# Tail of the kernel: final RMS norm and output store reworked across ScalarE, VectorE and GpSimd, with per-half waits in the expert combine

A Trainium2 kernel in raw Bass, reviewed for correctness before it was run.

## The reference

~~~python
import math
import jax, jax.numpy as jnp
from jax import lax
import numpy as np
D_MODEL = 1024
BATCH = 1
SEQ = 256
DEPTH = 2
GRID_W = 64
CTX_LEN = 256
EPS = 1e-6
N_BRANCH = 4
BRANCH_W = 512
POOL_GROUPS = 4
POOL_GC = BRANCH_W // POOL_GROUPS
POOL_WINDOWS = (2, 4, 8, 16)
DIFF_HEADS = 4
DIFF_DH = 64
DIFF_DV = BRANCH_W // DIFF_HEADS
DIFF_QBLOCK = 128
ROPE_BASE = 10000.0
SGU_GROUPS = 4
SGU_GC = BRANCH_W // SGU_GROUPS
SGU_CHUNK = 128
NA_HEADS = 8
NA_DH = BRANCH_W // NA_HEADS
NA_WIN_R = 8
NA_WIN_C = 16
N_EXPERTS = 16
EC_CAPACITY = 2
D_EXPERT = 1024
COL_SIZES = (
    DIFF_HEADS * 2 * DIFF_DH,
    BRANCH_W,
    BRANCH_W,
    BRANCH_W,
    DIFF_HEADS * 2 * DIFF_DH,
    BRANCH_W,
    BRANCH_W,
    BRANCH_W,
    BRANCH_W,
    N_BRANCH * D_MODEL,
)
KV_COLS = sum(COL_SIZES[:4])
IN_COLS = sum(COL_SIZES)
kernel_name = "hybrid_gated_branch_dit_block"
def rmsnorm(x, g):
    xf = x.astype(jnp.float32)
    y = xf * lax.rsqrt(jnp.mean(xf * xf, axis=-1, keepdims=True) + EPS)
    return y.astype(x.dtype) * g
def layernorm(x, g):
    xf = x.astype(jnp.float32)
    xc = xf - jnp.mean(xf, axis=-1, keepdims=True)
    y = xc * lax.rsqrt(jnp.mean(xc * xc, axis=-1, keepdims=True) + EPS)
    return y.astype(x.dtype) * g
def modulate(h, shift, scale):
    return h * (1 + scale) + shift
def split_cols(z, sizes):
    offs = np.cumsum(sizes)[:-1]
    return jnp.split(z, [int(o) for o in offs], axis=-1)
def rope_tables(T):
    t = jnp.arange(T)
    row = (t // GRID_W).astype(jnp.float32)
    col = (t % GRID_W).astype(jnp.float32)
    nf = DIFF_DH // 4
    inv = ROPE_BASE ** (-jnp.arange(nf, dtype=jnp.float32) / nf)
    ar = row[:, None] * inv
    ac = col[:, None] * inv
    return (jnp.cos(ar), jnp.sin(ar), jnp.cos(ac), jnp.sin(ac))
def rotate(x, cos, sin):
    x1, x2 = jnp.split(x, 2, axis=-1)
    return jnp.concatenate([x1 * cos - x2 * sin, x1 * sin + x2 * cos], axis=-1).astype(x.dtype)
def rope2d(x, tabs):
    cr, sr, cc, sc = [a[None, :, None, None, :] for a in tabs]
    xr, xcol = jnp.split(x, 2, axis=-1)
    return jnp.concatenate([rotate(xr, cr, sr), rotate(xcol, cc, sc)], axis=-1)
def pool_mixer(z, w_pool, scale):
    B, T, _ = z.shape
    zf = z.reshape(B, T, POOL_GROUPS, POOL_GC).astype(jnp.float32)
    cs = jnp.concatenate([jnp.zeros((B, 1, POOL_GROUPS, POOL_GC), jnp.float32),
                          jnp.cumsum(zf, axis=1)], axis=1)
    t = jnp.arange(T)
    means = []
    for g, w in enumerate(POOL_WINDOWS):
        lo = jnp.clip(t - w // 2, 0, T)
        hi = jnp.clip(t + w // 2, 0, T)
        cnt = (hi - lo).astype(jnp.float32)[None, :, None]
        means.append((cs[:, hi, g] - cs[:, lo, g]) / cnt)
    pooled = jnp.stack(means, axis=2)
    d = (pooled - zf).astype(z.dtype)
    y = jnp.einsum('btgc,gce->btge', d, w_pool)
    return y.reshape(B, T, BRANCH_W) * scale
def compute_lambda(lam_p, lam_init):
    lp = lam_p.astype(jnp.float32)
    return jnp.exp(jnp.sum(lp[0] * lp[1])) - jnp.exp(jnp.sum(lp[2] * lp[3])) + lam_init
def diff_attend(q, k, v, lam, lam_init, g):
    s = jnp.einsum('bqhmd,bkhmd->bhmqk', q, k).astype(jnp.float32) * (DIFF_DH ** -0.5)
    p = jax.nn.softmax(s, axis=-1)
    a = (p[:, :, 0] - lam * p[:, :, 1]).astype(v.dtype)
    o = jnp.einsum('bhqk,bkhe->bqhe', a, v)
    o = rmsnorm(o, g) * (1.0 - lam_init)
    return o.reshape(o.shape[0], o.shape[1], BRANCH_W)
def diff_latent(q, k, v, lam, lam_init, g):
    B, T = q.shape[0], q.shape[1]
    nb = T // DIFF_QBLOCK
    qb = jnp.moveaxis(q.reshape(B, nb, DIFF_QBLOCK, DIFF_HEADS, 2, DIFF_DH), 1, 0)
    ob = lax.map(lambda qi: diff_attend(qi, k, v, lam, lam_init, g), qb)
    return jnp.moveaxis(ob, 0, 1).reshape(B, T, BRANCH_W)
def dense_attend(q, k, v, heads, dh):
    B, Q, _ = q.shape
    K = k.shape[1]
    qh = q.reshape(B, Q, heads, dh)
    kh = k.reshape(B, K, heads, dh)
    vh = v.reshape(B, K, heads, dh)
    s = jnp.einsum('bqhd,bkhd->bhqk', qh, kh).astype(jnp.float32) * (dh ** -0.5)
    p = jax.nn.softmax(s, axis=-1).astype(v.dtype)
    return jnp.einsum('bhqk,bkhd->bqhd', p, vh).reshape(B, Q, heads * dh)
def na_latent(q, k, v, k_ctx, v_ctx, rpb):
    B, T, _ = q.shape
    rows = T // GRID_W
    kr = min(NA_WIN_R, rows)
    grid = lambda a: a.reshape(B, rows, GRID_W, NA_HEADS, NA_DH)
    qg, kg, vg = grid(q), grid(k), grid(v)
    kc = k_ctx.reshape(B, -1, NA_HEADS, NA_DH)
    vc = v_ctx.reshape(B, -1, NA_HEADS, NA_DH)
    cols = np.arange(GRID_W)
    col_start = np.clip(cols - NA_WIN_C // 2, 0, GRID_W - NA_WIN_C)
    col_idx = col_start[:, None] + np.arange(NA_WIN_C)[None, :]
    dc_idx = col_idx - cols[:, None] + (NA_WIN_C - 1)
    nloc = kr * NA_WIN_C
    scale = NA_DH ** -0.5
    def row_fn(args):
        r, q_row = args
        r0 = jnp.clip(r - kr // 2, 0, rows - kr)
        kwin = lax.dynamic_slice_in_dim(kg, r0, kr, axis=1)[:, :, col_idx]
        vwin = lax.dynamic_slice_in_dim(vg, r0, kr, axis=1)[:, :, col_idx]
        dr_idx = r0 + jnp.arange(kr) - r + (NA_WIN_R - 1)
        bias = rpb[:, dr_idx][:, :, dc_idx].transpose(0, 2, 1, 3)
        s_loc = jnp.einsum('bqhd,biqjhd->bhqij', q_row, kwin).astype(jnp.float32) * scale \
            + bias.astype(jnp.float32)[None]
        s_ctx = jnp.einsum('bqhd,bkhd->bhqk', q_row, kc).astype(jnp.float32) * scale
        s = jnp.concatenate([s_loc.reshape(B, NA_HEADS, GRID_W, nloc), s_ctx], axis=-1)
        p = jax.nn.softmax(s, axis=-1).astype(v.dtype)
        p_loc = p[..., :nloc].reshape(B, NA_HEADS, GRID_W, kr, NA_WIN_C)
        p_ctx = p[..., nloc:]
        return jnp.einsum('bhqij,biqjhd->bqhd', p_loc, vwin) + jnp.einsum('bhqk,bkhd->bqhd', p_ctx, vc)
    out = lax.map(row_fn, (jnp.arange(rows), jnp.moveaxis(qg, 1, 0)))
    return jnp.moveaxis(out, 0, 1).reshape(B, T, BRANCH_W)
def sgu_mixer(u, v, g, w_s, b):
    B, T, _ = u.shape
    n = T // SGU_CHUNK
    u = jax.nn.gelu(u)
    v = layernorm(jax.nn.gelu(v), g)
    vr = v.reshape(B, n, SGU_CHUNK, SGU_GROUPS, SGU_GC)
    f = jnp.einsum('gpq,bnqgc->bnpgc', w_s, vr) + b.T[None, None, :, :, None]
    return u * f.reshape(B, T, BRANCH_W)
def merge(branches, gates, w_br, w_out):
    B, T, _ = gates.shape
    br = jnp.stack(branches, axis=2)
    proj = jnp.einsum('btie,ied->btid', br, w_br)
    gsig = jax.nn.sigmoid(gates.reshape(B, T, N_BRANCH, D_MODEL))
    return jnp.sum(gsig * proj, axis=2) @ w_out
def token_mixer(hx, hc, tabs, p, lam, lam_init, with_ctx_out):
    B, T, _ = hx.shape
    w_in = p['w_in']
    dk, dv, nk, nv, dq, nq, pz, su, sv, gz = split_cols(hx @ w_in, COL_SIZES)
    dk_c, dv_c, nk_c, nv_c = split_cols(hc @ w_in[:, :KV_COLS], COL_SIZES[:4])
    dshape = lambda a: a.reshape(a.shape[0], a.shape[1], DIFF_HEADS, 2, DIFF_DH)
    vshape = lambda a: a.reshape(a.shape[0], a.shape[1], DIFF_HEADS, DIFF_DV)
    k_all = jnp.concatenate([dshape(dk_c), rope2d(dshape(dk), tabs)], axis=1)
    v_all = jnp.concatenate([vshape(dv_c), vshape(dv)], axis=1)
    diff_x = diff_latent(rope2d(dshape(dq), tabs), k_all, v_all, lam, lam_init, p['diff_subln_g'])
    na_x = na_latent(nq, nk, nv, nk_c, nv_c, p['na_rpb'])
    pool_x = pool_mixer(pz, p['pool_w'], p['pool_scale'])
    sgu_x = sgu_mixer(su, sv, p['sgu_norm_g'], p['sgu_w'], p['sgu_b'])
    out_x = merge([pool_x, diff_x, sgu_x, na_x], gz, p['w_br'], p['w_out'])
    if not with_ctx_out:
        return out_x, None
    dq_c, nq_c, pz_c, su_c, sv_c, gz_c = split_cols(hc @ w_in[:, KV_COLS:], COL_SIZES[4:])
    diff_c = diff_attend(dshape(dq_c), dshape(dk_c), vshape(dv_c), lam, lam_init, p['diff_subln_g'])
    na_c = dense_attend(nq_c, nk_c, nv_c, NA_HEADS, NA_DH)
    pool_c = pool_mixer(pz_c, p['pool_w'], p['pool_scale'])
    sgu_c = sgu_mixer(su_c, sv_c, p['sgu_norm_g'], p['sgu_w'], p['sgu_b'])
    out_c = merge([pool_c, diff_c, sgu_c, na_c], gz_c, p['w_br'], p['w_out'])
    return out_x, out_c
def ec_moe(h, router_w, w1, w3, w2):
    B, T, D = h.shape
    cap = EC_CAPACITY * T // N_EXPERTS
    aff = jax.nn.softmax((h @ router_w).astype(jnp.float32), axis=-1)
    gate, idx = lax.top_k(jnp.swapaxes(aff, 1, 2), cap)
    xs = jax.vmap(lambda hb, ib: hb[ib])(h, idx)
    hid = jax.nn.silu(jnp.einsum('becd,edf->becf', xs, w1)) * jnp.einsum('becd,edf->becf', xs, w3)
    y = jnp.einsum('becf,efd->becd', hid, w2) * gate[..., None].astype(h.dtype)
    return jax.vmap(lambda ib, yb: jnp.zeros((T, D), h.dtype).at[ib.reshape(-1)].add(yb.reshape(-1, D)))(idx, y)
def setup_inputs(seed: int = 0) -> dict:
    key = jax.random.key(seed)
    ks = jax.random.split(key, 24)
    nrm = lambda k, shape, s: jax.random.normal(k, shape, jnp.float32) * s
    D, L, E, F = D_MODEL, DEPTH, N_EXPERTS, D_EXPERT
    return {
        'x': nrm(ks[0], (BATCH, SEQ, D), 1.0),
        'c': nrm(ks[1], (BATCH, D), 1.0),
        'ctx': nrm(ks[2], (BATCH, CTX_LEN, D), 1.0),
        'c_ctx': nrm(ks[3], (D,), 1.0),
        'w_mod': nrm(ks[4], (L, D, 6 * D), 0.5 * D ** -0.5),
        'b_mod': nrm(ks[5], (L, 6 * D), 0.02),
        'norm1_g': 1.0 + nrm(ks[6], (L, D), 0.02),
        'norm2_g': 1.0 + nrm(ks[7], (L, D), 0.02),
        'w_in': nrm(ks[8], (L, D, IN_COLS), D ** -0.5),
        'pool_w': nrm(ks[9], (L, POOL_GROUPS, POOL_GC, POOL_GC), POOL_GC ** -0.5),
        'pool_scale': 1.0 + nrm(ks[10], (L, BRANCH_W), 0.1),
        'diff_lambda': nrm(ks[11], (L, 4, DIFF_DH), 0.1),
        'diff_subln_g': 1.0 + nrm(ks[12], (L, DIFF_DV), 0.02),
        'sgu_norm_g': 1.0 + nrm(ks[13], (L, BRANCH_W), 0.02),
        'sgu_w': nrm(ks[14], (L, SGU_GROUPS, SGU_CHUNK, SGU_CHUNK), SGU_CHUNK ** -0.5),
        'sgu_b': 1.0 + nrm(ks[15], (L, SGU_GROUPS, SGU_CHUNK), 0.1),
        'na_rpb': nrm(ks[16], (L, NA_HEADS, 2 * NA_WIN_R - 1, 2 * NA_WIN_C - 1), 0.1),
        'w_br': nrm(ks[17], (L, N_BRANCH, BRANCH_W, D), BRANCH_W ** -0.5),
        'w_out': nrm(ks[18], (L, D, D), D ** -0.5),
        'router_w': nrm(ks[19], (L, D, E), D ** -0.5),
        'moe_w1': nrm(ks[20], (L, E, D, F), D ** -0.5),
        'moe_w3': nrm(ks[21], (L, E, D, F), D ** -0.5),
        'moe_w2': nrm(ks[22], (L, E, F, D), F ** -0.5),
        'final_g': 1.0 + nrm(ks[23], (D,), 0.02),
    }
def reference(x, c, ctx, c_ctx, w_mod, b_mod, norm1_g, norm2_g, w_in, pool_w, pool_scale,
              diff_lambda, diff_subln_g, sgu_norm_g, sgu_w, sgu_b, na_rpb, w_br, w_out,
              router_w, moe_w1, moe_w3, moe_w2, final_g):
    T = x.shape[1]
    tabs = rope_tables(T)
    silu_c = jax.nn.silu(c)
    silu_cc = jax.nn.silu(c_ctx)
    x_lat, x_ctx = x, ctx
    for l in range(DEPTH):
        last = l == DEPTH - 1
        lam_init = 0.8 - 0.6 * math.exp(-0.3 * l)
        p = {'w_in': w_in[l], 'pool_w': pool_w[l], 'pool_scale': pool_scale[l],
             'diff_subln_g': diff_subln_g[l], 'sgu_norm_g': sgu_norm_g[l], 'sgu_w': sgu_w[l],
             'sgu_b': sgu_b[l], 'na_rpb': na_rpb[l], 'w_br': w_br[l], 'w_out': w_out[l]}
        lam = compute_lambda(diff_lambda[l], lam_init)
        sh1, sc1, g1, sh2, sc2, g2 = jnp.split(silu_c @ w_mod[l] + b_mod[l], 6, axis=-1)
        csh1, csc1, cg1, csh2, csc2, cg2 = jnp.split(silu_cc @ w_mod[l] + b_mod[l], 6, axis=-1)
        hx = modulate(rmsnorm(x_lat, norm1_g[l]), sh1[:, None], sc1[:, None])
        hc = modulate(rmsnorm(x_ctx, norm1_g[l]), csh1, csc1)
        mix_x, mix_c = token_mixer(hx, hc, tabs, p, lam, lam_init, not last)
        x_lat = x_lat + g1[:, None] * mix_x
        hx2 = modulate(rmsnorm(x_lat, norm2_g[l]), sh2[:, None], sc2[:, None])
        x_lat = x_lat + g2[:, None] * ec_moe(hx2, router_w[l], moe_w1[l], moe_w3[l], moe_w2[l])
        if not last:
            x_ctx = x_ctx + cg1 * mix_c
            hc2 = modulate(rmsnorm(x_ctx, norm2_g[l]), csh2, csc2)
            x_ctx = x_ctx + cg2 * ec_moe(hc2, router_w[l], moe_w1[l], moe_w3[l], moe_w2[l])
    return rmsnorm(x_lat, final_g)
_drawn_inputs = setup_inputs
def setup_inputs(seed=0):
    import zlib
    import numpy as np
    out = dict(_drawn_inputs(seed))
    spreads = {}
    factors = {'norm1_g': 5.33,
     'norm2_g': 5.848,
     'diff_lambda': 3.451,
     'diff_subln_g': 8.0,
     'sgu_norm_g': 8.0,
     'sgu_b': 3.22,
     'na_rpb': 8.0,
     'final_g': 2.908}
    for name, (base, spread) in spreads.items():
        noise = np.random.default_rng([zlib.crc32(name.encode()), seed]).standard_normal(out[name].shape)
        drawn = base * np.exp(spread * noise) if base else spread * noise
        out[name] = __import__('jax').numpy.asarray(drawn.astype(out[name].dtype))
    for name, factor in factors.items():
        out[name] = (out[name] * factor).astype(out[name].dtype)
    return out
~~~

## The kernel before

This version passed the check below.

Parts that the change does not touch are left out, as marked.

~~~python
import math
from contextlib import ExitStack
import numpy as np
import concourse.bass as bass
from concourse import mybir
D = 1024
T = 256
L = 2
GRID_W = 64
NBR = 4
E = 16
CAP = 2 * T // E
NA_C = 16
RPB_R, RPB_C = 15, 31
POOL_W = (2, 4, 8, 16)
EPS = 1e-6
KD = D // 128
MQ = 256
PQ = D // MQ
NEG = -1.0e30
NSLOT = 6
ESLOT = 12
EXTRA = NSLOT // 2
GROUPS = [("su", "f", 3584), ("sv", "t", 4096), ("pz", "f", 3072), ("dk", "f", 0), ("dv", "t", 512),
          ("nk", "f", 1024), ("nv", "t", 1536), ("dq", "f", 2048), ("nq", "f", 2560)]
KV = ("dk", "dv", "nk", "nv")
GATE_COL = 4608
AUX = ("rope", "f", "pool")
POOL_AFTER = (("dq", 2), ("dq", 3), ("nq", 0), ("nq", 1))
NW = 4 * len(GROUPS)
NC_ALL = NW + NBR * KD + KD
MERGE_ORDER = (0, 2, 1, 3)
C_ID, C_FLIP, C_PERM = 0, 128, 256
C_COS, C_SIN = 384, 640
C_TRI, C_ONE = 896, 1024
C_IOTA, C_MASK = 1152, 1184
C_SELC, C_SELR, C_SELY = 1248, 1250, 1506
C_CNT = 1634
C_ALL = C_CNT + 4 * 16
P_POOLW, P_SGUW, P_RW, P_SGUB, P_LAM = 0, 512, 1024, 1152, 1664
RW_COLS = KD * E + 128 - E
P_PSC, P_SUBG, P_SGUG = 1920, 1924, 1925
P_ALL = 1929
S_N1, S_N2, S_C, S_B = 0, 16, 32, 48
S_ALL = S_B + 4 * KD * L
# ... lines 46 to 169 left out
def build(nc, A, out):
    f32, f32r = mybir.dt.float32, mybir.dt.float32r
    ACT = mybir.ActivationFunctionType
    ALU = mybir.AluOpType
    AX = mybir.AxisListType
    ds = bass.ds
    ctx = ExitStack()
    with ctx:
        def sb(name, shape, dt=f32, where=ctx):
            return where.enter_context(nc.sbuf_tensor(name, shape, dt))
        def signal(name, *per_layer):
            return Signal(ctx.enter_context(nc.semaphore(name)), list(per_layer))
        def counter(name):
            return ctx.enter_context(nc.semaphore(name))
# ... lines 184 to 212 left out
        PS = ctx.enter_context(nc.psum_tensor("PS", [128, 8, 512], f32))
# ... lines 214 to 248 left out
        top = unit_of(6)[0:32, 768:800]
        fin_out = unit_of(0, 1)
        fin_gain = unit_of(1)[:, 0:D]
        ident = cst[:, C_ID:C_ID + 128]
        cosT, sinT = cst[:, C_COS:C_COS + T], cst[:, C_SIN:C_SIN + T]
        iota1 = cst[:, C_IOTA:C_IOTA + CAP]
        ss, ms, rstd = small[:, 0:4], small[:, 4:8], small[:, 8:12]
        half = small[:, 12:16]
        nmx = small[:, 16:20].rearrange("p (a b) -> p a b", a=2)
# ... lines 258 to 272 left out
        NT = [2 * streams(l) for l in range(L)]
        norms = [(0, 0, 2), (0, 1, streams(0)), (1, 0, 2), (1, 1, streams(1)), (2, 0, 1)]
        loaded = [counter(f"slot_loaded{i}") for i in range(NSLOT)]
        e_loaded = [counter(f"expert_loaded{i}") for i in range(ESLOT)]
        e_freed = [counter(f"expert_freed{i}") for i in range(ESLOT)]
        extra_loaded = [counter(f"extra_loaded{i}") for i in range(EXTRA)]
        extra_used = counter("extra_used")
        consts_loaded = counter("consts_loaded")
        x_loaded = counter("x_loaded")
        par_loaded = counter("par_loaded")
        bias_loaded = counter("bias_loaded")
        bias_masked = signal("bias_masked", 1, 1)
        half_ready = counter("half_ready")
        cond_ready = counter("cond_ready")
        MOD0 = 2 * PQ
        MODS = [len(mod_steps(l)[0]) + len(mod_steps(l)[1]) for l in range(L)]
        MS = [MOD0 + MODS[0], MODS[1]]
        mod_half = signal("mod_half", *MS)
        mod_sum = signal("mod_sum", *MS)
        mod_part = signal("mod_part", *MS)
        mod_cols = signal("mod_cols", 3, 1)
        mod_ready = signal("mod_ready", 3, 1)
        MODULATED = [(0, 1), (0, 2), (0, 3), (1, 1)]
        NGB = [PQ * streams(l) + PQ for l in range(L)]
        gate_bc = signal("gate_bc", *NGB)
        gate_rows = signal("gate_rows", *NGB)
        NN = [2 * n for _, _, n in norms]
        sq_done = signal("sq_done", *NN)
        rstd_done = signal("rstd_done", *[n for _, _, n in norms])
        xn_ready = signal("xn_ready", *NN)
        xt_ready = signal("xt_ready", *[4 * n for _, _, n in norms[:4]])
        tmp_act = signal("tmp_act", *[2 * n for _, _, n in norms[:4]])
        tmp_dve = signal("tmp_dve", *[2 * n for _, _, n in norms[:4]])
        h_hi = signal("h_hi", *[4 * n for _, _, n in norms[:4]])
        h_lo = signal("h_lo", *[4 * n for _, _, n in norms[:4]])
        w_hi = signal("w_hi", NC_ALL, NC_ALL)
        w_lo = signal("w_lo", NC_ALL, NC_ALL)
        chunk_sum = signal("chunk_sum", NC_ALL, NC_ALL)
        rw_hi = signal("rw_hi", 1, 1)
        rw_lo = signal("rw_lo", 1, 1)
        WU = [w_units(l) for l in range(L)]
        aux_sum = signal("aux_sum", *[sum(u["kind"] in AUX for u in us) for us, _ in WU])
        tile_sum = signal("tile_sum", *[max(u.get("sums", 0) for u in us) for us, _ in WU])
        w_act = signal("w_act", *[n["act"] for _, n in WU])
        w_dve = signal("w_dve", *[n["dve"] for _, n in WU])
        dve_step = counter("dve_step")
        pool_step = counter("pool_step")
        lam_prod = signal("lam_prod", 1, 1)
        lam_exp = signal("lam_exp", 1, 1)
# ... lines 322 to 326 left out
        BL = [attention_blocks(l) for l in range(L)]
        NB = [len(b) for b in BL]
        TU = [tr_units(l) for l in range(L)]
# ... lines 330 to 337 left out
        NG = [n // 4 for n in NB]
# ... lines 339 to 342 left out
        NM = NBR * KD
# ... lines 344 to 347 left out
        HALF = NM // 2
# ... lines 349 to 353 left out
        m_lo = signal("m_lo", KD, KD)
        x_back = counter("x_back")
        mix_sum = signal("mix_sum", *[2 * n for n in NT])
        mix_gated = signal("mix_gated", *[2 * n for n in NT])
# ... lines 358 to 370 left out
        GE = [128 // (CAP * streams(l)) for l in range(L)]
        NP = [E // g for g in GE]
        def packs(name, n0, n1):
            return signal(name, n0 * NP[0], n1 * NP[1])
        sel_ready = packs("sel_ready", 2, 1)
        selg_ready = packs("selg_ready", 2, 1)
# ... lines 377 to 380 left out
        xs_mul = packs("xs_mul", 4, 2)
        xs_ready = packs("xs_ready", 4, 2)
        combT_made = packs("combT_made", 1, 1)
        combT_ready = packs("combT_ready", 1, 1)
        h1_sum = packs("h1_sum", 1, 1)
        h3_sum = packs("h3_sum", 1, 1)
        sil_ready = packs("sil_ready", 2, 2)
        hid_ready = packs("hid_ready", 2, 2)
        hidT_made = packs("hidT_made", 2, 2)
        hidT_act = packs("hidT_act", 1, 1)
        hidT_dve = packs("hidT_dve", 1, 1)
        y_sum = packs("y_sum", 1, 1)
        y_ready = packs("y_ready", 2, 2)
        comb_sum = packs("comb_sum", 2 * NT[0], 2 * NT[1])
        comb_x = packs("comb_x", 2 * NT[0], 2 * NT[1])
        fin_ready = counter("fin_ready")
        out_stored = counter("out_stored")
        e_uses = [len(range(s, 12 * E - EXTRA, ESLOT)) for s in range(ESLOT)]
        def e_place(n, first):
            if first and ESLOT <= n < ESLOT + EXTRA:
                return n - ESLOT, None, None
            if not first or n >= ESLOT:
                n -= EXTRA
            return None, n % ESLOT, n // ESLOT
        MERGE = [merge_steps(l) for l in range(L)]
        items, item_at = [], {}
        def item(kind, l, idx, release):
            item_at[kind, l, idx] = (len(items) % NSLOT, len(items) // NSLOT)
            items.append((kind, l, idx, release))
        def branch_items(n):
            if n < HALF - 1:
# ... lines 412 to 458 left out
        def _(sync):
# ... lines 460 to 465 left out
            def load_items(lo, hi):
                for n in range(lo, hi):
                    kind, l, idx, _ = items[n]
                    if n >= NSLOT:
                        sync.wait_ge(*items[n - NSLOT][3])
                    dst = ring[:, n % NSLOT, :]
                    if kind == "mod":
# ... lines 473 to 494 left out
                    else:
                        src = w_out_v[l, idx - NW - NM]
                    sync.dma_start(dst, src).then_inc(loaded[n % NSLOT], 16)
            sync.dma_start(stay[:, :], A["stay"]).then_inc(consts_loaded, 16)
            sync.dma_start(cst[:, :], A["cst"]).then_inc(consts_loaded, 16)
            sync.dma_start(bm[:, :, :], A["b_mod"].rearrange("l (a b) -> a l b", b=MQ)).then_inc(consts_loaded, 16)
            load_items(0, 4)
            sync.dma_start(x[:, 0:2, :], A["x"].rearrange("o (m p) d -> p (o m) d", p=128)).then_inc(x_loaded, 16)
            sync.dma_start(x[:, 2:4, :], A["ctx"].rearrange("o (m p) d -> p (o m) d", p=128)).then_inc(x_loaded, 16)
            at_item = 4
            for l in range(L):
# ... lines 506 to 508 left out
                G = GE[l]
                def load_pack(i, first):
                    n = 0
                    for w in experts:
                        for j in range(4):
                            for g in range(G):
                                src = w[l, ds(i * (G * 4) + (g * 4 + j), 1), :, :].rearrange("k p n -> p (k n)")
                                extra, s, turn = e_place(n, first)
                                if extra is not None:
                                    if extra == 0:
                                        for m in range(end - NSLOT, end):
                                            sync.wait_ge(*items[m][3])
                                    sync.dma_start(xspace[extra], src)\
                                        .then_inc(extra_loaded[extra], 16)
                                else:
                                    sync.wait_ge(e_freed[s], i * G + (l * (e_uses[s] + 1) + 1 + turn))
                                    sync.dma_start(espace[s], src)\
                                        .then_inc(e_loaded[s], 16)
                                n += 1
                load_pack(0, True)
                with sync.Fori(1, NP[l]) as i:
                    load_pack(i, False)
                sync.wait_ge(extra_used, EXTRA * (l + 1))
            sync.wait_ge(e_freed[1], L * (e_uses[1] + 1))
            sync.dma_start(fin_gain, A["final_g"]).then_inc(consts_loaded, 16)
            out_v = out.rearrange("o (m p) d -> p (o m) d", p=128)
            for m in range(2):
                sync.wait_ge(fin_ready, m + 1)
                sync.dma_start(out_v[:, m, :], fin_out[:, m * D:(m + 1) * D]).then_inc(out_stored, 16)
            sync.wait_ge(out_stored, 32)
        @block.tensor
        def _(pe):
            def mm(o, a, b, first, last):
                return nc.tensor.matmul(o, a, b, start=first, stop=last)
            def take(key):
                slot, use = item_at[key]
                pe.wait_ge(loaded[slot], 16 * (use + 1))
                return ring[:, slot, :]
            def three(o, wh, wl, ah, al, first, last, weights_move):
                if weights_move:
                    mm(o, ah, wh, first, False)
                    mm(o, ah, wl, False, False)
                    return mm(o, al, wh, False, last)
# ... lines 552 to 626 left out
            for l in range(L):
                NS = streams(l)
# ... lines 629 to 865 left out
                G, R = GE[l], CAP * NS
                W = G * CAP
# ... lines 868 to 900 left out
                def expert(i, first, w):
# ... lines 902 to 904 left out
                    for j in range(4):
                        for g in range(G):
                            extra, s, turn_ = e_place(n + g, first)
                            if extra is not None:
                                pe.wait_ge(extra_loaded[extra], 16 * (l + 1))
                            else:
                                pe.wait_ge(e_loaded[s], i * (16 * G) + 16 * (l * e_uses[s] + turn_ + 1))
                        for kk in range(2):
                            k = 2 * j + kk
                            for h in range(2):
                                for g in range(G):
                                    extra, s, _ = e_place(n + g, first)
                                    space = espace[s] if extra is None else xspace[extra]
                                    ins = nc.tensor.matmul(
                                        PS[g * R:(g + 1) * R, bank + h, :], src[:, k, g * R:(g + 1) * R],
                                        space[:, kk * D + h * 512:kk * D + (h + 1) * 512],
                                        start=(k == 0), stop=(k == KD - 1), tile_position=(0, g * R))
                                    if kk == 1 and h == 1 and not (j == 3 and g == G - 1):
                                        ins.then_inc(e_freed[s] if extra is None else extra_used, 1)
                        n += G
                    ins.then_inc(done_.sem, 1)
                    when(done_, 1, 1, i)
                    pe.sem_inc(e_freed[e_place(n - 1, first)[1]], 1)
                def combine(i):
                    when(combT_ready, 1, 1, i)
                    when(y_ready, 2, 2, i)
                    for c in range(2 * NT[l]):
                        m, h = c // 2, c % 2
                        if c >= 2:
                            when(comb_x, 2 * NT[l], c - 1, i)
                        mm(PS[:, 6 + c % 2, :], combT[:, m, :], ysb[:, h * 512:(h + 1) * 512], True, True)\
                            .then_inc(comb_sum.sem, 1)
                def pack(i, first, last):
                    when(xs_ready, 2 * NS, 2 * NS, i)
                    expert(i, first, 0)
                    if not first:
                        combine(i - 1)
                    expert(i, first, 1)
                    if not first:
                        when(comb_x, 2 * NT[l], 2 * NT[l], i - 1)
                    if not last:
                        gather(i + 1)
                    turn_hidden(i)
                    if not last:
# ... lines 949 to 955 left out
                pack(0, True, False)
                with pe.Fori(1, NP[l] - 1) as i:
                    pack(i, False, False)
                pack(NP[l] - 1, False, True)
                combine(NP[l] - 1)
                pe.wait_ge(*comb_x.at(l, 2 * NT[l] * NP[l]))
        @block.scalar
        def _(act):
# ... lines 964 to 967 left out
            def high(l, j):
# ... lines 969 to 972 left out
                if j >= 2:
                    act.wait_ge(*chunk_sum.at(l, j - 1))
                nc.scalar.activation(wr[:, j % 2, 0, :], ring[:, slot, :], ACT.Copy).then_inc(w_hi.sem, 1)
            def squares(nn, n_streams, written=None):
                for m in range(2 * n_streams):
                    if written is not None:
                        sig, layer, before = written
                        act.wait_ge(*sig.at(layer, before + 2 * m + 2))
                    nc.scalar.activation(sil if nn % 2 == 0 else sq_junk, x[:, m, :], ACT.Square, accum_out=ss[:, m:m + 1])\
                        .then_inc(sq_done.sem, 1)
                    act.wait_ge(*sq_done.at(nn, m + 1))
            def modulate(nn, norm, n_streams):
                act.wait_ge(*mod_ready.at(*MODULATED[nn]))
# ... lines 986 to 1012 left out
            for l in range(L):
                NS = streams(l)
# ... lines 1015 to 1019 left out
                act.wait_ge(par_loaded, 16 * (l + 1))
                nc.scalar.activation(rwr[:, 0, :], par[:, P_RW:P_RW + RW_COLS], ACT.Copy).then_inc(rw_hi.sem, 1)
                act.wait_ge(*lam_prod.at(l, 1))
                nc.scalar.activation(lam[:, 2:4], lam[:, 0:2], ACT.Exp).then_inc(lam_exp.sem, 1)
                units, counts = WU[l]
                n_aux = 0
                for u in units:
# ... lines 1027 to 1032 left out
                    if u["kind"] == "pool":
                        g = u["g"]
                        act.wait_ge(*aux_sum.at(l, n_aux))
                        nc.scalar.activation(region["pz"][:, g, 0:tok], bank[:, 0:tok], ACT.Copy,
                                             scale=par[:, P_PSC + g:P_PSC + g + 1]).then_inc(w_act.sem, 1)
                        continue
                    if u["kind"] == "tile":
# ... lines 1040 to 1050 left out
                    elif u["name"] == "dq":
                        nc.scalar.activation(o, bank[:, 0:w], ACT.Copy, scale=0.125).then_inc(w_act.sem, 1)
                    else:
                        nc.scalar.activation(o, bank[:, 0:w], ACT.Copy).then_inc(w_act.sem, 1)
                blocks, nb = BL[l], NB[l]
                tr, tr_n = TU[l]
                def attention(i_):
                    for u in tr:
                        if u["slot"] == i_ and u["kind"] == "o":
# ... lines 1060 to 1063 left out
                            if kind == "diff":
                                act.wait_ge(*lam_ready.at(l, 1))
                                nc.scalar.activation(dst, src, ACT.Copy, scale=subg).then_inc(at_act.sem, 1)
                            else:
                                nc.scalar.activation(dst, src[:, :, ::-1],
                                                     ACT.Copy).then_inc(at_act.sem, 1)
                    if i_ < nb:
                        kind, s, qt, h = blocks[i_]
# ... lines 1072 to 1081 left out
                    for u in tr:
                        if u["slot"] == i_ and u["by"] == "act" and u["kind"] == "p":
# ... lines 1084 to 1089 left out
                            nc.scalar.activation(at[:, u["t"] % 2, 0:nkt * 128], PS[:, 2 + u["t"] % 2, 0:nkt * 128],
                                                 ACT.Copy).then_inc(at_act.sem, 1)
                    g = (i_ - 5) // 4
                    if (i_ - 5) % 4 == 0 and 0 <= g < NG[l] and blocks[4 * g][0] == "diff":
# ... lines 1094 to 1113 left out
                def projection_high(n):
# ... lines 1115 to 1118 left out
                    if n >= HALF + 2:
                        act.wait_ge(*projs.at(l, n - 1))
                    nc.scalar.activation(wbr[:, n % 2, 0, :], ring[:, slot, 0:512], ACT.Copy).then_inc(wbr_hi.sem, 1)
                for u in MERGE[l]:
                    n = u["n"]
# ... lines 1124 to 1127 left out
                    for what, arg in unit_events(u):
                        if what == "att":
                            attention(arg)
                        elif what == "gates" and arg == 1:
                            act.wait_ge(*chunk_sum.at(l, NW + n + 1))
                            if n >= 2:
                                act.wait_ge(*merged.at(l, n - 1))
                            nc.scalar.activation(sgt[:, n % 2, 0:tok], PS[:, 5, 0:tok], ACT.Tanh, scale=0.5)\
                                .then_inc(sigs.sem, 1)
                            high(l, NW + n + 2)
# ... lines 1138 to 1144 left out
                for k in range(KD):
# ... lines 1146 to 1148 left out
                    act.wait_ge(*chunk_sum.at(l, NW + NM))
                    nc.scalar.activation(hTr[:, 0, k, 0:tok], mT[l][:, k, :], ACT.Copy, scale=0.5).then_inc(m_hi.sem, 1)
                if l == 0:
                    act.wait_ge(*m_lo.at(l, KD))
# ... lines 1153 to 1158 left out
                act.wait_ge(*logitsT.at(l, 1))
                nc.scalar.activation(work[0:E, 8, 0:tok], PS[0:E, 0, 0:tok], ACT.Copy).then_inc(logits_copied.sem, 1)
                act.wait_ge(*r_max.at(l, 1))
                for m in range(NT[l]):
# ... lines 1163 to 1167 left out
                def token_copy(i):
                    when(gathered, 2, 1, i)
                    nc.scalar.activation(toks[:, 0:512], PS[:, 6, :], ACT.Copy).then_inc(tok_act.sem, 1)
                def pack(i, last):
                    when(h1_sum, 1, 1, i)
                    for h in range(2):
                        nc.scalar.activation(sil[:, h * 512:(h + 1) * 512], PS[:, h, :], ACT.Silu)\
                            .then_inc(sil_ready.sem, 1)
                    if not last:
                        when(hid_ready, 2, 2, i)
                        token_copy(i + 1)
                    when(hidT_made, 2, 1, i)
                    nc.scalar.activation(hidT[:, 0:4, :].rearrange("p a b -> p (a b)"), PS[:, 0, :], ACT.Copy)\
                        .then_inc(hidT_act.sem, 1)
                    when(combT_made, 1, 1, i)
                    nc.scalar.activation(combT[:, 0:NT[l], :].rearrange("p a b -> p (a b)"), PS[:, 6, 0:NT[l] * 128],
                                         ACT.Copy).then_inc(combT_ready.sem, 1)
                token_copy(0)
                with act.Fori(0, NP[l] - 1) as i:
                    pack(i, False)
                pack(NP[l] - 1, True)
            squares(4, 1, (comb_x, L - 1, 2 * NT[L - 1] * (NP[L - 1] - 1)))
        @block.gpsimd
        def _(pool):
            steps = [0]
            def step(ins):
                steps[0] += 1
                ins.then_inc(pool_step, 1)
                pool.wait_ge(pool_step, steps[0])
            rpb_v = A["na_rpb"]
            def load_bias(l):
                for h in range(8):
                    for r in range(2):
                        start = ((l * 8 + h) * RPB_R + (RPB_R // 2 - 3)) * RPB_C + RPB_C * r + RPB_C // 2 - 63
                        src = bass.AP(tensor=rpb_v.tensor, offset=rpb_v.offset + start,
                                      ap=[[1, 64], [RPB_C, 6], [1, GRID_W]])
                        pool.dma_start(nab[64 * r:64 * r + 64, h, :].rearrange("p (i c) -> p i c", i=6), src)\
                            .then_inc(bias_loaded, 16)
            def inverse_root(sq, mean, root, n, scale, ready):
                step(pool.tensor_scalar(mean[:, 0:n], sq, scale, EPS, ALU.mult, ALU.add))
                pool.tensor_tensor(root[:, 0:n], mean[:, 0:n], half[:, 0:n], ALU.pow).then_inc(ready, 1)
            def norm_roots(nn, n_streams):
                for s in range(n_streams):
                    pool.wait_ge(*sq_done.at(nn, 2 * s + 2))
                    c = slice(2 * s, 2 * s + 2)
                    inverse_root(ss[:, c], ms[:, c], rstd[:, c], 2, 1.0 / D, rstd_done.sem)
            pool.memset(cond[:, :, :], 0.0).then_inc(cond_ready, 1)
            pool.memset(half, -0.5).then_inc(half_ready, 1)
            pool.wait_ge(half_ready, 1)
            for l in range(L):
                NS = streams(l)
# ... lines 1219 to 1221 left out
                pool.dma_start(par[:, :], A["par"][l]).then_inc(par_loaded, 16)
                norm_roots(2 * l, 2)
                if l == 0:
                    pool.wait_ge(*mod_ready.at(0, 1))
                load_bias(l)
                pool.wait_ge(*v_stats.at(l, 1))
                inverse_root(vmv[:, 0:2 * NS, 1], vms, vrstd, 2 * NS, 1.0, v_rstd.sem)
                n = last_of(WU[l][0], "pz", "w")
                pool.wait_ge(*w_act.at(l, n["act"]))
                pool.wait_ge(*w_dve.at(l, n["dve"]))
                pool.wait_ge(consts_loaded, 48)
                PW = T + 16
                za, zb = (work[:, 2 * i_:2 * i_ + 2, :].rearrange("p a b -> p (a b)")[:, 0:2 * PW].rearrange(
                    "p (s t) -> p s t", s=2) for i_ in (0, 1))
                for g, w in enumerate(POOL_W):
                    z = region["pz"][:, g, 0:tok].rearrange("p (s t) -> p s t", s=NS)
                    step(pool.memset(za[:, 0:NS, 0:8], 0.0))
                    step(pool.memset(za[:, 0:NS, T + 8:PW], 0.0))
                    step(pool.tensor_copy(za[:, 0:NS, 8:8 + T], z))
                    cur, nxt, n, span = za, zb, PW, 1
                    while span < w:
                        n -= span
                        step(pool.tensor_tensor(nxt[:, 0:NS, 0:n], cur[:, 0:NS, 0:n], cur[:, 0:NS, span:span + n],
                                                ALU.add))
                        cur, nxt, span = nxt, cur, 2 * span
                    c0 = 8 - w // 2
                    step(pool.tensor_scalar(nxt[:, 0:NS, 8:T - 8], cur[:, 0:NS, c0 + 8:c0 + T - 8], 1.0 / w, None, ALU.mult))
                    for e in range(2):
                        cnt = cst[:, C_CNT + g * 16 + 8 * e:C_CNT + g * 16 + 8 * e + 8].unsqueeze(1).broadcast_to([128, NS, 8])
                        o = e * (T - 8)
                        step(pool.tensor_tensor(nxt[:, 0:NS, o:o + 8], cur[:, 0:NS, c0 + o:c0 + o + 8], cnt, ALU.mult))
                    pool.tensor_tensor(z, nxt[:, 0:NS, 0:T], z, ALU.subtract).then_inc(pooled.sem, 1)
                    pool.wait_ge(*pooled.at(l, g + 1))
                pool.wait_ge(bias_loaded, 16 * 16 * (l + 1))
                tb = nab[:, :, :].rearrange("p h (i c) -> p (h i) c", c=GRID_W)
                pool.tensor_tensor(tb, tb, cst[:, C_MASK:C_MASK + GRID_W].unsqueeze(1).broadcast_to([128, 48, GRID_W]),
                                   ALU.add).then_inc(bias_masked.sem, 1)
                for g in range(NG[l] // 2):
                    pool.wait_ge(*o_ss.at(l, g + 1))
                    inverse_root(oss[:, 0:4], oms, orstd, 4, 1.0 / 128, o_rstd.sem)
                norm_roots(2 * l + 1, NS)
            norm_roots(4, 1)
        @block.vector
        def _(dve):
            steps = [0]
            def step(ins):
                steps[0] += 1
                ins.then_inc(dve_step, 1)
                dve.wait_ge(dve_step, steps[0])
            def low(l, j):
                if j >= NC_ALL:
                    return
                slot, _ = item_at["chunk", l, j]
                dve.wait_ge(*w_hi.at(l, j + 1))
                nc.vector.tensor_tensor(wr[:, j % 2, 1, :], ring[:, slot, :], wr[:, j % 2, 0, :].bitcast(f32),
                                        ALU.subtract).then_inc(w_lo.sem, 1)
            def mod_out(l, n):
                dve.wait_ge(*mod_sum.at(l, n + 1))
                nc.vector.tensor_copy(modp[:, n % 2, :], PS[:, mod_bank(l, n), 0:MQ]).then_inc(mod_part.sem, 1)
            def mod_columns(l, ml, norm, sec):
                dve.wait_ge(*mod_cols.at(l, sec))
                cols = PS[:, 7, 256 + 32 * norm:288 + 32 * norm].rearrange("p (a k s) -> p a s k", a=2, s=2)
                g0 = (S_N1 if norm == 0 else S_N2) + KD * ml
                shift, scale = (stay[:, b:b + KD].unsqueeze(1).broadcast_to([128, 2, KD])
                                for b in (S_B + KD * (4 * ml + 2 * norm), S_B + KD * (4 * ml + 2 * norm + 1)))
                step(nc.vector.scalar_tensor_tensor(out=modA[:, norm, :, :], in0=cols[:, 1, :, :], scalar=1.0, in1=scale,
                                                    op0=ALU.add, op1=ALU.add))
                for s in range(2):
                    step(nc.vector.tensor_tensor(modA[:, norm, s, :], modA[:, norm, s, :], stay[:, g0:g0 + KD], ALU.mult))
                nc.vector.tensor_tensor(modB[:, norm, :, :], cols[:, 0, :, :], shift, ALU.add).then_inc(mod_ready.sem, 1)
            def normalise(nn, s):
                dve.wait_ge(*rstd_done.at(nn, s + 1))
                for m in range(2 * s, 2 * s + 2):
                    nc.vector.tensor_scalar(xn[:, m, :], x[:, m, :], rstd[:, m:m + 1], None, ALU.mult)\
                        .then_inc(xn_ready.sem, 1)
            def modulate(nn, norm, n_streams):
# ... lines 1298 to 1330 left out
            for l in range(L):
                NS = streams(l)
# ... lines 1333 to 1355 left out
                for u in units:
# ... lines 1357 to 1359 left out
                    if u.get("by") == "dve":
# ... lines 1361 to 1382 left out
                        else:
# ... lines 1384 to 1393 left out
                            elif u["name"] == "dq":
                                nc.vector.tensor_scalar(o, bank[:, 0:w], 0.125, None, ALU.mult).then_inc(w_dve.sem, 1)
                            else:
                                nc.vector.tensor_copy(o, bank[:, 0:w]).then_inc(w_dve.sem, 1)
# ... lines 1398 to 1490 left out
                EARLY = 4
# ... lines 1492 to 1569 left out
                ins.then_inc(aff_ready.sem, 1)
                step(nc.vector.memset(selg[:, :, :], 0.0))
                RE = NS * E
                dve.wait_ge(*affT_made.at(l, 1))
                step(nc.vector.tensor_copy(afT[0:RE, :], PS[0:RE, 1, 0:T]))
                src = afT[0:RE, :]
                for r in range(CAP // 8):
                    step(nc.vector.max(top[0:RE, 8 * r:8 * r + 8], src))
                    step(nc.vector.match_replace(afR[0:RE, (r + 1) % 2, :], top[0:RE, 8 * r:8 * r + 8], src, -1.0))
                    src = afR[0:RE, (r + 1) % 2, :]
                assert (CAP // 8) % 2 == 0
# ... lines 1581 to 1608 left out
                    when(gathered, 2, 2, i)
                    nc.vector.tensor_copy(toks[:, 512:1024], PS[:, 7, :]).then_inc(tok_dve.sem, 1)
                def token_modulate(i):
                    c = 0
                    for bk in range(2):
                        when(xs_made, 2, bk + 1, i)
                        for s in range(NS):
                            o = xsT[:, 4 * bk:4 * bk + 4, :].rearrange("p k (g s c) -> p k g s c", g=G, s=NS)[:, :, :, s, :]
                            src = PS[:, 2 + bk, :].rearrange("p (k s g c) -> p k s g c", k=4, s=NS, g=G)[:, :, s, :, :]
                            ga = modA[:, 1, s, 4 * bk:4 * bk + 4].unsqueeze(2).unsqueeze(2).broadcast_to([128, 4, G, CAP])
                            sh = modB[:, 1, s, 4 * bk:4 * bk + 4].unsqueeze(2).unsqueeze(2).broadcast_to([128, 4, G, CAP])
                            nc.vector.tensor_tensor(o, src, ga, ALU.mult).then_inc(xs_mul.sem, 1)
                            c += 1
                            when(xs_mul, 2 * NS, c, i)
                            nc.vector.tensor_tensor(o, o, sh, ALU.add).then_inc(xs_ready.sem, 1)
                def add_combined(i):
                    for c in range(2 * NT[l]):
                        m, h = c // 2, c % 2
                        when(comb_sum, 2 * NT[l], c + 1, i)
                        xs_ = x[:, m, h * 512:(h + 1) * 512]
                        nc.vector.tensor_tensor(xs_, xs_, PS[:, 6 + c % 2, :], ALU.add).then_inc(comb_x.sem, 1)
                def pack(i, first, last):
                    if not first:
                        when(combT_made, 1, 1, i - 1)
                    select_weights(i)
                    if not last:
                        when(selg_ready, NS, NS, i)
                        select(i + 1)
                    if not first:
                        add_combined(i - 1)
                    when(h3_sum, 1, 1, i)
                    for h in range(2):
# ... lines 1641 to 1648 left out
                        .then_inc(hidT_dve.sem, 1)
                    if not last:
                        token_modulate(i + 1)
                    when(y_sum, 1, 1, i)
                    for h in range(2):
                        nc.vector.tensor_tensor(ysb[:, h * 512:(h + 1) * 512], PS[:, 4 + h, :],
                                                g2r[:, h * 512:(h + 1) * 512], ALU.mult).then_inc(y_ready.sem, 1)
                G = GE[l]
                select(0)
                token_copy(0)
                token_modulate(0)
                pack(0, True, False)
                with dve.Fori(1, NP[l] - 1) as i:
                    pack(i, False, False)
                pack(NP[l] - 1, False, True)
                add_combined(NP[l] - 1)
                dve.wait_ge(*comb_x.at(l, 2 * NT[l] * NP[l]))
            dve.wait_ge(*rstd_done.at(4, 1))
            dve.wait_ge(consts_loaded, 64)
            for m in range(2):
                o_ = fin_out[:, m * D:(m + 1) * D]
                step(nc.vector.tensor_scalar(o_, x[:, m, :], rstd[:, m:m + 1], None, ALU.mult))
                nc.vector.tensor_tensor(o_, o_, fin_gain, ALU.mult).then_inc(fin_ready, 1)
def layout(inputs):
    a = {k: np.ascontiguousarray(np.asarray(v)) for k, v in inputs.items()}
    cols = lambda v, n: np.ascontiguousarray(v.reshape(n, 128).T)
    pairs = lambda v: np.ascontiguousarray(v.reshape(PQ, 128, 2).transpose(1, 0, 2).reshape(128, KD))
    wide = lambda v: np.broadcast_to(v.reshape(1, -1), (128, v.size))
    par = np.zeros((L, 128, P_ALL), np.float32)
    stay = np.zeros((128, S_ALL), np.float32)
    for l in range(L):
        par[l, :, P_POOLW:P_POOLW + 512] = a["pool_w"][l].transpose(1, 0, 2).reshape(128, 512)
        par[l, :, P_SGUW:P_SGUW + 512] = a["sgu_w"][l].transpose(2, 0, 1).reshape(128, 512)
        par[l, :, P_SGUB:P_SGUB + 512] = wide(a["sgu_b"][l])
        par[l, :, P_LAM:P_LAM + 256] = wide(a["diff_lambda"][l])
        par[l, :, P_RW:P_RW + KD * E] = a["router_w"][l].reshape(PQ, 128, 2, E).transpose(1, 0, 2, 3).reshape(128, KD * E)
        par[l, :, P_PSC:P_PSC + 4] = cols(a["pool_scale"][l], 4)
        par[l, :, P_SUBG:P_SUBG + 1] = cols(a["diff_subln_g"][l], 1)
# ... lines 1687 to 1698 left out
def kernel(**inputs):
# ... lines 1700 to 1703 left out
    aps = {k: nc.dram_tensor(f"in_{k}", v.shape, mybir.dt.from_np(v.dtype), kind="ExternalInput").ap()
           for k, v in arrays.items()}
    out = nc.dram_tensor("out", (1, T, D), mybir.dt.float32, kind="ExternalOutput").ap()
# ... lines 1707 to 1710 left out
~~~

## The change

The change shortens the serial tail after the last expert pack. VectorE multiplies each finished token tile by `fin_gain` as soon as its two combine chunks are added, while ScalarE sums the squares and GpSimd computes the inverse root one tile at a time. The remaining scaling by `rstd` is then split by columns, with ScalarE taking the first 512 and VectorE the last 512 of each tile, and each tile is stored when both halves are ready. The combine matmuls also start once their own half of `ysb` is written rather than waiting for both halves.

~~~diff
--- before.py
+++ after.py
@@ -297,9 +297,9 @@
         gate_bc = signal("gate_bc", *NGB)
         gate_rows = signal("gate_rows", *NGB)
         NN = [2 * n for _, _, n in norms]
         sq_done = signal("sq_done", *NN)
-        rstd_done = signal("rstd_done", *[n for _, _, n in norms])
+        rstd_done = signal("rstd_done", *[n for _, _, n in norms[:4]], 2)
         xn_ready = signal("xn_ready", *NN)
         xt_ready = signal("xt_ready", *[4 * n for _, _, n in norms[:4]])
         tmp_act = signal("tmp_act", *[2 * n for _, _, n in norms[:4]])
         tmp_dve = signal("tmp_dve", *[2 * n for _, _, n in norms[:4]])
@@ -392,8 +392,9 @@
         y_sum = packs("y_sum", 1, 1)
         y_ready = packs("y_ready", 2, 2)
         comb_sum = packs("comb_sum", 2 * NT[0], 2 * NT[1])
         comb_x = packs("comb_x", 2 * NT[0], 2 * NT[1])
+        fin_scaled = counter("fin_scaled")
         fin_ready = counter("fin_ready")
         out_stored = counter("out_stored")
         e_uses = [len(range(s, 12 * E - EXTRA, ESLOT)) for s in range(ESLOT)]
         def e_place(n, first):
@@ -532,9 +533,9 @@
             sync.wait_ge(e_freed[1], L * (e_uses[1] + 1))
             sync.dma_start(fin_gain, A["final_g"]).then_inc(consts_loaded, 16)
             out_v = out.rearrange("o (m p) d -> p (o m) d", p=128)
             for m in range(2):
-                sync.wait_ge(fin_ready, m + 1)
+                sync.wait_ge(fin_ready, 2 * m + 2)
                 sync.dma_start(out_v[:, m, :], fin_out[:, m * D:(m + 1) * D]).then_inc(out_stored, 16)
             sync.wait_ge(out_stored, 32)
         @block.tensor
         def _(pe):
@@ -926,12 +927,13 @@
                     when(done_, 1, 1, i)
                     pe.sem_inc(e_freed[e_place(n - 1, first)[1]], 1)
                 def combine(i):
                     when(combT_ready, 1, 1, i)
-                    when(y_ready, 2, 2, i)
                     for c in range(2 * NT[l]):
                         m, h = c // 2, c % 2
-                        if c >= 2:
+                        if c < 2:
+                            when(y_ready, 2, c + 1, i)
+                        else:
                             when(comb_x, 2 * NT[l], c - 1, i)
                         mm(PS[:, 6 + c % 2, :], combT[:, m, :], ysb[:, h * 512:(h + 1) * 512], True, True)\
                             .then_inc(comb_sum.sem, 1)
                 def pack(i, first, last):
@@ -1186,8 +1188,13 @@
                 with act.Fori(0, NP[l] - 1) as i:
                     pack(i, False)
                 pack(NP[l] - 1, True)
             squares(4, 1, (comb_x, L - 1, 2 * NT[L - 1] * (NP[L - 1] - 1)))
+            for m in range(2):
+                act.wait_ge(*rstd_done.at(4, m + 1))
+                act.wait_ge(fin_scaled, m + 1)
+                o_ = fin_out[:, m * D:m * D + 512]
+                nc.scalar.activation(o_, o_, ACT.Copy, scale=rstd[:, m:m + 1]).then_inc(fin_ready, 1)
         @block.gpsimd
         def _(pool):
             steps = [0]
             def step(ins):
@@ -1259,9 +1266,11 @@
                 for g in range(NG[l] // 2):
                     pool.wait_ge(*o_ss.at(l, g + 1))
                     inverse_root(oss[:, 0:4], oms, orstd, 4, 1.0 / 128, o_rstd.sem)
                 norm_roots(2 * l + 1, NS)
-            norm_roots(4, 1)
+            for m in range(2):
+                pool.wait_ge(*sq_done.at(4, m + 1))
+                inverse_root(ss[:, m:m + 1], ms[:, m:m + 1], rstd[:, m:m + 1], 1, 1.0 / D, rstd_done.sem)
         @block.vector
         def _(dve):
             steps = [0]
             def step(ins):
@@ -1620,10 +1629,10 @@
                             nc.vector.tensor_tensor(o, src, ga, ALU.mult).then_inc(xs_mul.sem, 1)
                             c += 1
                             when(xs_mul, 2 * NS, c, i)
                             nc.vector.tensor_tensor(o, o, sh, ALU.add).then_inc(xs_ready.sem, 1)
-                def add_combined(i):
-                    for c in range(2 * NT[l]):
+                def add_combined(i, chunks=range(2 * NT[l])):
+                    for c in chunks:
                         m, h = c // 2, c % 2
                         when(comb_sum, 2 * NT[l], c + 1, i)
                         xs_ = x[:, m, h * 512:(h + 1) * 512]
                         nc.vector.tensor_tensor(xs_, xs_, PS[:, 6 + c % 2, :], ALU.add).then_inc(comb_x.sem, 1)
@@ -1660,16 +1669,22 @@
                 pack(0, True, False)
                 with dve.Fori(1, NP[l] - 1) as i:
                     pack(i, False, False)
                 pack(NP[l] - 1, False, True)
-                add_combined(NP[l] - 1)
-                dve.wait_ge(*comb_x.at(l, 2 * NT[l] * NP[l]))
-            dve.wait_ge(*rstd_done.at(4, 1))
+                if l < L - 1:
+                    add_combined(NP[l] - 1)
+                    dve.wait_ge(*comb_x.at(l, 2 * NT[l] * NP[l]))
             dve.wait_ge(consts_loaded, 64)
             for m in range(2):
-                o_ = fin_out[:, m * D:(m + 1) * D]
-                step(nc.vector.tensor_scalar(o_, x[:, m, :], rstd[:, m:m + 1], None, ALU.mult))
-                nc.vector.tensor_tensor(o_, o_, fin_gain, ALU.mult).then_inc(fin_ready, 1)
+                add_combined(NP[l] - 1, (2 * m, 2 * m + 1))
+                when(comb_x, 2 * NT[l], 2 * m + 2, NP[l] - 1)
+                nc.vector.tensor_tensor(fin_out[:, m * D:(m + 1) * D], x[:, m, :], fin_gain, ALU.mult)\
+                    .then_inc(fin_scaled, 1)
+            for m in range(2):
+                dve.wait_ge(*rstd_done.at(4, m + 1))
+                dve.wait_ge(fin_scaled, m + 1)
+                o_ = fin_out[:, m * D + 512:(m + 1) * D]
+                nc.vector.tensor_scalar(o_, o_, rstd[:, m:m + 1], None, ALU.mult).then_inc(fin_ready, 1)
 def layout(inputs):
     a = {k: np.ascontiguousarray(np.asarray(v)) for k, v in inputs.items()}
     cols = lambda v, n: np.ascontiguousarray(v.reshape(n, 128).T)
     pairs = lambda v: np.ascontiguousarray(v.reshape(PQ, 128, 2).transpose(1, 0, 2).reshape(128, KD))
~~~

## The check

The check is the build for the chip, then a run in the instruction-level simulator with its race detector on. The run must end, and the outputs must be finite and agree with the reference within bounds. The ways it can end:

A. it passes
B. a data race: two accesses to the same memory (SBUF, PSUM or DRAM) that nothing orders, a PSUM bank conflict among them
C. a semaphore race: a wait that different increments can meet, or an increment or clear that is not ordered with a wait and can change what the wait sees
D. deadlock or hang: instructions wait on each other for ever, whether the build finds the cycle, the simulator stops, or the run times out
E. NaN or inf turns up in an output or on the way
F. wrong values: finite, but they differ from the reference by more than the check allows
G. a read of memory that was never written or still holds another tile's data, or an access out of bounds
H. the build refuses the kernel: no space, an operand or instruction that the hardware rules do not allow, or a check of the builder such as low-precision accumulation
I. the chip stops the program with an error

## The review, before the run

**`fin_ready` (least trusted).** Before, only VectorE incremented it, in tile order, so `fin_ready >= m + 1` named tile m. Now two engines increment it:
- ScalarE: `nc.scalar.activation(o_, o_, ACT.Copy, ...).then_inc(fin_ready, 1)`, giving A0 and A1.
- VectorE: `nc.vector.tensor_scalar(o_, o_, ...).then_inc(fin_ready, 1)`, giving V0 and V1.

Sync waits `sync.wait_ge(fin_ready, 2 * m + 2)`, which is 2 and then 4. Four is the full count and is sound. Two is meant to be A0+V0, but A0+A1 or V0+V1 also reach it.

Something would have to order V0 before A1, and A0 before V1.
- A1 waits for `rstd_done.at(4, 2)` from GpSimd and `fin_scaled >= 2`. VectorE raises `fin_scaled` to 2 in its first loop, before it issues V0, so neither wait implies V0.
- V1 waits for the same two values, and neither implies A0.

The V0+V1 case is plausible in time. A0 cannot issue until ScalarE has finished `squares` for both tiles. V1 needs only one short GpSimd root after that, and its 512-column fp32 `tensor_scalar` can run faster than ScalarE's 512 columns. The store of tile 0 would then read columns 0:512 while A0 is still rewriting them. Even when the timing is kind, the wait at 2 has no unique set of increments behind it. The visible code elsewhere keeps one semaphore per engine (`w_act`/`w_dve`, `tok_act`/`tok_dve`, `hidT_act`/`hidT_dve`). The repair is one counter per engine, with Sync waiting for m+1 on both.

**`fin_scaled`.** VectorE alone increments it, in order, and both consumers wait for m+1. Safe.

**`rstd_done`.** The last entry is now 2. GpSimd raises it once per tile after `sq_done.at(4, m + 1)`, and ScalarE and VectorE both wait for m+1. The columns of `ss`, `ms` and `rstd` are disjoint per tile. Safe.

**`fin_out` reuse.** It is first written after `consts_loaded >= 64`, so after the gain load, which waits for `e_freed[1]` at its final count. Layer 1 places 12·16−3 = 189 tiles in 12 slots. The last use of slot 0 is index 180 and of slot 1 is index 181, and PE runs them in that order. If units map to expert slots, as the existing wait suggests, the earlier write is safe.

**Deadlock.** VectorE now waits for the gain before its last adds. That load depends on expert matmuls, which precede `y_sum`, which VectorE has already passed. It does not depend on the last combine. No cycle.

**`add_combined` split.** Layer 1 has NT=2, so four chunks, called as (0,1) and (2,3). PE chunk 2 waits for `comb_x` 1 and chunk 3 for 2, and both are raised in the m=0 call. `when(comb_x, ..., 2 * m + 2, ...)` orders the `x` writes before the gain multiply. The default `range(2 * NT[l])` binds per layer, and `l` is still L-1 after the loop. Safe.

**Combine's `y_ready`.** Chunk c<2 reads half h=c and waits for c+1. VectorE writes the halves in that order. Bank 6 is still guarded by `combT_ready`, and bank 7 still waits for both halves. Later chunks inherit both waits. Safe.

**`x` reads.** ScalarE squares tile m after `comb_x` reaches 2m+2 of the last pack, while VectorE adds into the other tile only. Safe.

**Column coverage, numerics and operands.** 0:512 and 512:1024 cover each tile. x·gain·rstd only reorders the products. A Copy with a `[128,1]` scale is already used for pooling. No new reads of unwritten memory.

Chances: A 7%, B 13%, C 75%, D 1%, E 0.5%, F 2%, G 0.5%, H 0.5%, I 0.5%.

Forecast: C

## The result

The version failed with a semaphore race.

~~~text
SemaphoreRace: Activation (I-10766) increments semaphore 234:fin_ready from 2 to 3 and is not ordered after SP (I-1184)'s wait for it >= 2, which can be met by DVE (I-13318) (incremented it to 1) and also by this update: on hardware the wait may pass after either.
~~~

## The repair

A later version passed the same check. Against the failing version:

~~~diff
--- before.py
+++ after.py
@@ -388,19 +388,20 @@
         hid_ready = packs("hid_ready", 2, 2)
         hidT_made = packs("hidT_made", 2, 2)
         hidT_act = packs("hidT_act", 1, 1)
         hidT_dve = packs("hidT_dve", 1, 1)
         y_sum = packs("y_sum", 1, 1)
         y_ready = packs("y_ready", 2, 2)
         comb_sum = packs("comb_sum", 2 * NT[0], 2 * NT[1])
         comb_x = packs("comb_x", 2 * NT[0], 2 * NT[1])
         fin_scaled = counter("fin_scaled")
-        fin_ready = counter("fin_ready")
+        fin_act = counter("fin_act")
+        fin_dve = counter("fin_dve")
         out_stored = counter("out_stored")
         e_uses = [len(range(s, 12 * E - EXTRA, ESLOT)) for s in range(ESLOT)]
         def e_place(n, first):
             if first and ESLOT <= n < ESLOT + EXTRA:
                 return n - ESLOT, None, None
             if not first or n >= ESLOT:
                 n -= EXTRA
             return None, n % ESLOT, n // ESLOT
         MERGE = [merge_steps(l) for l in range(L)]
@@ -528,19 +529,20 @@
                                 n += 1
                 load_pack(0, True)
                 with sync.Fori(1, NP[l]) as i:
                     load_pack(i, False)
                 sync.wait_ge(extra_used, EXTRA * (l + 1))
             sync.wait_ge(e_freed[1], L * (e_uses[1] + 1))
             sync.dma_start(fin_gain, A["final_g"]).then_inc(consts_loaded, 16)
             out_v = out.rearrange("o (m p) d -> p (o m) d", p=128)
             for m in range(2):
-                sync.wait_ge(fin_ready, 2 * m + 2)
+                sync.wait_ge(fin_act, m + 1)
+                sync.wait_ge(fin_dve, m + 1)
                 sync.dma_start(out_v[:, m, :], fin_out[:, m * D:(m + 1) * D]).then_inc(out_stored, 16)
             sync.wait_ge(out_stored, 32)
         @block.tensor
         def _(pe):
             def mm(o, a, b, first, last):
                 return nc.tensor.matmul(o, a, b, start=first, stop=last)
             def take(key):
                 slot, use = item_at[key]
                 pe.wait_ge(loaded[slot], 16 * (use + 1))
@@ -1187,19 +1189,19 @@
                 token_copy(0)
                 with act.Fori(0, NP[l] - 1) as i:
                     pack(i, False)
                 pack(NP[l] - 1, True)
             squares(4, 1, (comb_x, L - 1, 2 * NT[L - 1] * (NP[L - 1] - 1)))
             for m in range(2):
                 act.wait_ge(*rstd_done.at(4, m + 1))
                 act.wait_ge(fin_scaled, m + 1)
                 o_ = fin_out[:, m * D:m * D + 512]
-                nc.scalar.activation(o_, o_, ACT.Copy, scale=rstd[:, m:m + 1]).then_inc(fin_ready, 1)
+                nc.scalar.activation(o_, o_, ACT.Copy, scale=rstd[:, m:m + 1]).then_inc(fin_act, 1)
         @block.gpsimd
         def _(pool):
             steps = [0]
             def step(ins):
                 steps[0] += 1
                 ins.then_inc(pool_step, 1)
                 pool.wait_ge(pool_step, steps[0])
             rpb_v = A["na_rpb"]
             def load_bias(l):
@@ -1677,19 +1679,19 @@
             for m in range(2):
                 add_combined(NP[l] - 1, (2 * m, 2 * m + 1))
                 when(comb_x, 2 * NT[l], 2 * m + 2, NP[l] - 1)
                 nc.vector.tensor_tensor(fin_out[:, m * D:(m + 1) * D], x[:, m, :], fin_gain, ALU.mult)\
                     .then_inc(fin_scaled, 1)
             for m in range(2):
                 dve.wait_ge(*rstd_done.at(4, m + 1))
                 dve.wait_ge(fin_scaled, m + 1)
                 o_ = fin_out[:, m * D + 512:(m + 1) * D]
-                nc.vector.tensor_scalar(o_, o_, rstd[:, m:m + 1], None, ALU.mult).then_inc(fin_ready, 1)
+                nc.vector.tensor_scalar(o_, o_, rstd[:, m:m + 1], None, ALU.mult).then_inc(fin_dve, 1)
 def layout(inputs):
     a = {k: np.ascontiguousarray(np.asarray(v)) for k, v in inputs.items()}
     cols = lambda v, n: np.ascontiguousarray(v.reshape(n, 128).T)
     pairs = lambda v: np.ascontiguousarray(v.reshape(PQ, 128, 2).transpose(1, 0, 2).reshape(128, KD))
     wide = lambda v: np.broadcast_to(v.reshape(1, -1), (128, v.size))
     par = np.zeros((L, 128, P_ALL), np.float32)
     stay = np.zeros((128, S_ALL), np.float32)
     for l in range(L):
         par[l, :, P_POOLW:P_POOLW + 512] = a["pool_w"][l].transpose(1, 0, 2).reshape(128, 512)
~~~

## Why

The fault is the final counter `fin_ready`, which the change gives to two engines. ScalarE scales columns 0:512 of each tile with `nc.scalar.activation(o_, o_, ACT.Copy, scale=rstd[:, m:m + 1]).then_inc(fin_ready, 1)`. VectorE scales columns 512:1024 with `nc.vector.tensor_scalar(o_, o_, rstd[:, m:m + 1], None, ALU.mult).then_inc(fin_ready, 1)`. Each loop runs two trips, so there are four increments: A0 and A1 from ScalarE, V0 and V1 from VectorE.

The Sync queue reads the counter with `sync.wait_ge(fin_ready, 2 * m + 2)`. The second wait is for 4, the full count, so it names all four increments. The first wait is for 2 and is meant to say A0 and V0. Three pairs reach 2: A0 with V0, A0 with A1, and V0 with V1.

Nothing rules out the two wrong pairs. A1 waits for `rstd_done.at(4, m + 1)` from GpSimd and for `fin_scaled` at 2. VectorE raises `fin_scaled` to 2 in its first loop, which stands before the loop that issues V0. Neither wait of A1 therefore orders it after V0. V1 waits for the same two values, and neither comes from A0.

The tool's message fits this count. It says DVE brought `fin_ready` to 1. VectorE issues V0 before V1, so that was V0. Activation then raised it from 2 to 3, and the wait for `>= 2` on SP could be met by that DVE update or by this Activation update.

The message does not say who made the step from 1 to 2. If it was A0, the reported update is A1, which could stand in for V0. If it was V1, the reported update is A0, the very increment the wait should have required. Either reading is the same fault.

In the version before the change, VectorE alone incremented `fin_ready`, in tile order. There `fin_ready >= m + 1` could only mean tile m.

The repair replaces `fin_ready` with `fin_act = counter("fin_act")` and `fin_dve = counter("fin_dve")`. ScalarE increments the first, VectorE the second, and Sync waits for both:

`sync.wait_ge(fin_act, m + 1)`
`sync.wait_ge(fin_dve, m + 1)`

Each counter now has one incrementing engine, which works through the tiles in order. The value m+1 therefore names that engine's half of tile m. This cures the fault, because the store of tile 0 now really follows both halves. It does not merely quiet the checker.

The repair changes only the declarations, the two increments and the wait. The rest of the change stands as it was in the version that passed. That covers the per-tile `rstd_done`, `fin_scaled`, the split of `add_combined`, the gain multiply moved ahead of the scaling, and the per-half `y_ready` waits in `combine`. None of these caused the failure.

Keeping one counter and waiting for 4 before both stores should also remove the ambiguity, at the price of delaying the first store (not run).

The message reports the ambiguous wait, not a data race or a wrong value.

## On a chip

Yes, it could do harm: the store of tile 0 could start with one half of its columns not yet multiplied by `rstd`, and no later store rewrites that tile. This rests on the code and on the Trainium skill's "Trainium Architecture — The Big Picture", which says the engines run in parallel and synchronise only through semaphores. Nothing was run on a chip, so how often the wrong pair would come first is not known.

## The review in hindsight

The review forecast C and named the counter, the wait and the repair that was later made. The deciding step was to list which increments can bring the count to 2: "Two is meant to be A0+V0, but A0+A1 or V0+V1 also reach it." It then looked for an edge that would exclude the wrong pairs, and found that "VectorE raises `fin_scaled` to 2 in its first loop, before it issues V0, so neither wait implies V0".

It also cleared the other parts of the change: `rstd_done`, `fin_scaled`, the `add_combined` split, `y_ready` and, on the condition that units map to expert slots, the reuse of `fin_out`. The repaired version keeps all of these and passed.

The review called V0+V1 plausible in time. The forecast did not depend on whether that pair came first.

## What to carry to other kernels

When work that one engine did is split over two, check every semaphore that the single engine used to increment. Different sets of increments can then reach a threshold below the full count, unless other waits order the two engines. List every set of increments that can reach the threshold, and for each wrong set look for a wait that excludes it. One counter per engine, with the consumer waiting on both, passed here.
